# A change to a kernel

A Trainium2 kernel in raw Bass. Each change is traced through the code before it is run; then its result is given, and at the end why.

## The inputs

From the reference program:

~~~python
D_MODEL = 1024
BATCH = 1
SEQ = 512
DEPTH = 2
CHUNK = 64
MEM_LEN = 256
SGU_BLOCK = 128
A_GROUPS = 4
A_WIDTH = D_MODEL // 2
A_GROUP_DIM = A_WIDTH // A_GROUPS
POOL_WINDOWS = (2, 4, 8, 16)
B_WIDTH = D_MODEL // 2
B_GROUP_DIM = B_WIDTH // len(POOL_WINDOWS)
C_WIDTH = D_MODEL
CONV_K = 3
XATTN_HEADS = 4
XATTN_HEAD_DIM = D_MODEL // XATTN_HEADS
D_FF = ((8 * D_MODEL // 3 + 127) // 128) * 128
FFN_CONV_K = 3
LN_EPS = 1e-5
DEEPNORM_ALPHA = (2 * DEPTH) ** 0.25
DEEPNORM_BETA = (8 * DEPTH) ** -0.25
N_EVEN = (DEPTH + 1) // 2
N_ODD = DEPTH // 2
DEPTH_2 = 1
HEAD_DIM = 64
D_RWKV = 512
D_ATT = 512
D_MIX = D_RWKV + D_ATT
N_RWKV_HEADS = D_RWKV // HEAD_DIM
N_ATT_HEADS = D_ATT // HEAD_DIM
LORA_W = 64
LORA_A = 64
N_LEFT_CHUNKS = 8
BAND = (N_LEFT_CHUNKS + 1) * CHUNK
REL_CLIP = 128
N_REL = CHUNK + REL_CLIP
RMS_EPS = 1e-6
GN_EPS = 64e-5
D_SHIFT = 4 * D_RWKV + LORA_W + LORA_A
D_IN = D_SHIFT + 4 * D_ATT
_drawn_inputs = setup_inputs
def setup_inputs(seed=0):
    out = dict(first_inputs(seed))
    for name, value in second_inputs(seed + 1).items():
        if name != "x":
            out[name + "_2"] = value
    return out
def setup_inputs(seed=0):
    import zlib
    import numpy as np
    out = dict(_drawn_inputs(seed))
    spreads = {}
    factors = {'sgu_ln_g': 7.416,
     'sgu_ln_b': 8.0,
     'sgu_b': 2.964,
     'ffn_conv_b': 8.0,
     'b_ada_2': 4.616,
     'w2_2': 5.457,
     'k_k_2': 39.01,
     'k_a_2': 6.187,
     'lnx_g_2': 4.535,
     'lnx_b_2': 26.996,
     'q_norm_g_2': 8.0,
     'k_norm_g_2': 8.0,
     'rel_bias_2': 6.832}
    for name, (base, spread) in spreads.items():
        noise = np.random.default_rng([zlib.crc32(name.encode()), seed]).standard_normal(out[name].shape)
        drawn = base * np.exp(spread * noise) if base else spread * noise
        out[name] = jnp.asarray(drawn.astype(out[name].dtype))
    for name, factor in factors.items():
        out[name] = (out[name] * factor).astype(out[name].dtype)
    return out
~~~

## The kernel

This version passes the check below. Parts that the changes do not touch are left out, as marked.

~~~python
from contextlib import ExitStack
import concourse.bass as bass
from concourse import mybir
F = mybir.dt.float32
FR = mybir.dt.float32r
ALU = mybir.AluOpType
ACT = mybir.ActivationFunctionType
AX = mybir.AxisListType
P = 128
D = 1024
T = 512
DFF = 2816
ALPHA = 4.0 ** 0.25
NR = 4
NH = 5
# ... lines 16 to 31 left out
    def up(self, *names):
        self.n += self.step
        for name in names:
            self.values[name] = self.n
        self.latest[self.engine] = (self.sem, self.n)
        return self.sem, self.step
    def at(self, name):
        return self.sem, 1 if self.counted is None else self.counted[name]
class Banks:
# ... lines 41 to 43 left out
    def take(self, name):
        i = self.idle.pop(0)
        self.former[name], self.holder[i], self.place[name] = self.holder.get(i), name, i
        return self.tiles[i]
    def back(self, *names):
        self.idle += [self.place[name] for name in names]
    def tile(self, name):
        return self.tiles[self.place[name]]
    def vacant(self, name):
        old = self.former[name]
        if old is None or self.counted is None:
            return []
        return [self.counted[old]]
    def empties(self, name, sig, *events):
        got = sig.up(*events)
        self.values[name] = (sig.sem, sig.n)
        return got
def build(nc, I, out):
    with ExitStack() as ctx:
        def sb(name, shape, dt=F):
            return ctx.enter_context(nc.sbuf_tensor(name, shape, dt))
        XR = sb("XR", [P, 4, D])
        RAW = [sb(f"RAW{i}", [P, 2, 512]) for i in range(NR)]
        GB = sb("GB", [P, 2048])
# ... lines 68 to 72 left out
        SCR = sb("SCR", [P, 3136])
        CST = sb("CST", [P, 144])
        VEC = sb("VEC", [P, 384])
        SM = sb("SM", [P, 256])
        with ExitStack() as operands:
            XH, XL = [operands.enter_context(nc.sbuf_tensor(name, [P, 8, T], FR)) for name in ("XH", "XL")]
# ... lines 79 to 82 left out
        VH, VL = [[sb(f"{name}{i}", [P, 2, 512]) for i in range(NH)] for name in ("VH", "VL")]
        LAST = sb("LAST", [P, 4096])
        PS = [ctx.enter_context(nc.psum_tensor(f"ps{i}", [P, 512], F)) for i in range(8)]
# ... lines 86 to 92 stand in the diff
        def semaphore(name):
            if name not in sems:
# ... lines 95 to 97 left out
        for engines in (None, nc):
            latest, sigs = {}, {}
            def sig(name, engine, step=1):
                if name not in sigs:
                    sigs[name] = Sig(semaphore(name), step, engine, latest, counted and counted[0][name])
# ... lines 103 to 109 stand in the diff
                counted = ({k: s.values for k, s in sigs.items()}, ps.values)
            else:
                block = ctx.enter_context(nc.Block())
                block.tensor(runs[0])
                block.vector(runs[1])
                block.scalar(runs[2])
# ... lines 116 to 122 stand in the diff
    stats = SM[:, 64:112].rearrange("p (t j s) -> p t j s", t=4, j=2)
    mv = SM[:, 112:120].rearrange("p (t s) -> p t s", s=2)
    vr, rs = SM[:, 120:124], SM[:, 124:128]
    def big(off, n, a=None):
        v = BIG[:, off:off + n]
        return v if a is None else v.rearrange("p (a b) -> p a b", a=a)
# ... lines 129 to 207 left out
        w_panels(("in2", name), "w_in_2", 4 * j - 3 * (j > 1), n // 128)
    for b in range(2):
# ... lines 210 to 217 stand in the diff
        return RAW[raw_of[i]]
    def halves_of(i):
        return WH[half_of[i]], WL[half_of[i]]
# ... lines 221 to 223 left out
    w_hi, w_lo = sig("w_hi", "A"), sig("w_lo", "V")
    gemm, turn = sig("gemm", "PE"), sig("turn", "PE")
    x_hi, x_lo = sig("x_hi", "A"), sig("x_lo", "V")
    cst_in, vec_in = sig("cst_in", "dma", 16), sig("vec_in", "dma", 16)
    mem_in = [sig(f"mem_in{q}", "dma", 16) for q in range(2)]
    x_in = [sig(f"x_in{i}", "dma", 16) for i in range(5)]
# ... lines 230 to 236 stand in the diff
    ln_v, ln_g = sig("ln_v", "V"), sig("ln_g", "G")
    mix_pe, mix_a, mix_v, mix_g = sig("mix_pe", "PE"), sig("mix_a", "A"), sig("mix_v", "V"), sig("mix_g", "G")
# ... lines 239 to 246 left out
    def hi_to(e, n):
        while made["hi"] < min(n, n_chunks):
            i = made["hi"]
            w = chunks[i][1]
            e.wait_ge(*w_in[raw_of[i]].at(i))
            if before(half_of, i) is not None:
                e.wait_ge(*gemm.at(("used", before(half_of, i))))
            if half_of[i] > 2 and i >= n_out2:
                e.wait_ge(*x_lo.at(("y2", 7)))
            e.activation(halves_of(i)[0][:, :, 0:w], raw(i)[:, :, 0:w], ACT.Copy).then_inc(*w_hi.up(i))
            made["hi"] += 1
    def lo_to(e, n):
        while made["lo"] < min(n, n_chunks):
            i = made["lo"]
            w = chunks[i][1]
            wh, wl = halves_of(i)
            e.wait_ge(*w_hi.at(i))
            e.tensor_tensor(wl[:, :, 0:w], raw(i)[:, :, 0:w], wh[:, :, 0:w].bitcast(F),
                            ALU.subtract).then_inc(*w_lo.up(i))
            made["lo"] += 1
# ... lines 267 to 282 left out
    def mm3(e, o, lh, ll, rh, rl, start, stop):
        e.matmul(o, lh, rh, start=start, stop=False)
        e.matmul(o, lh, rl, start=False, stop=False)
        return e.matmul(o, ll, rh, start=False, stop=stop)
    def xa_x(kt, t):
        return XH[:, kt, 128 * t:128 * t + 128], XL[:, kt, 128 * t:128 * t + 128]
    def gemm_t(e, stage, nm, ntok=T, side=None, ready=None, order=(0, 1, 2, 3)):
        i0 = first[stage]
        bs = [ps.take((stage, m)) for m in range(nm)]
        for c in range(4):
            i = i0 + c
            wh, wl = halves_of(i)
            e.wait_ge(*w_lo.at(i))
            if ready and c == 0:
                for kt in range(2):
                    e.wait_ge(*ready(x_hi, kt))
                    for m in range(nm):
                        ms = slice(128 * m, 128 * m + 128)
                        if kt == 0:
                            for w in ps.vacant((stage, m)):
                                e.wait_ge(*w)
                        e.matmul(bs[m][:, 0:ntok], wh[:, kt, ms], XH[:, kt, 0:ntok], start=kt == 0, stop=False)
                        e.matmul(bs[m][:, 0:ntok], wl[:, kt, ms], XH[:, kt, 0:ntok], start=False, stop=False)
                    e.wait_ge(*ready(x_lo, kt))
                    for m in range(nm):
                        r = e.matmul(bs[m][:, 0:ntok], wh[:, kt, 128 * m:128 * m + 128], XL[:, kt, 0:ntok], start=False,
                                     stop=False)
                r.then_inc(*gemm.up(("used", i)))
                continue
            for m in range(nm):
                if c == 0:
                    for w in ps.vacant((stage, m)):
                        e.wait_ge(*w)
                for k in range(2):
                    kt = 2 * c + k
                    if ready and m == 0:
                        e.wait_ge(*ready(x_lo, kt))
                    ms = slice(128 * m, 128 * m + 128)
                    r = mm3(e, bs[m][:, 0:ntok], wh[:, k, ms], wl[:, k, ms], XH[:, kt, 0:ntok], XL[:, kt, 0:ntok],
                            kt == 0, kt == 7)
                    if kt == 7:
                        r.then_inc(*gemm.up((stage, m), *[("used", i)] * (m == nm - 1)))
                    elif m == nm - 1 and k == 1:
                        r.then_inc(*gemm.up(("used", i)))
                if side and m == 1:
                    side()
            if side:
                side()
        ps.back(*[(stage, m) for m in order[:nm]])
# ... lines 332 to 362 left out
        bs = [ps.take(("kvv", l, n, t)) for t in range(2)]
# ... lines 364 to 393 left out
        i0 = first[stage]
        bs = [ps.take((stage, m)) for m in range(nm)]
        for half in range(2):
# ... lines 397 to 423 left out
    def gemm_n(e, stage, xs, nc4, nt=4, final=None, ready=None, side=None):
        i0 = first[stage]
        bs = [ps.take((stage, t)) for t in range(nt)]
        cut = nc4 - 4 if final else nc4
        def part(c, t):
            i = i0 + c
            wh, wl = halves_of(i)
# ... lines 431 to 469 left out
    def turn_act(e, n, t, hi=XH, halves=(0, 1)):
        for q in halves:
            e.wait_ge(*turn.at((n, t, q)))
            e.activation(hi[:, 4 * q:4 * q + 4, 128 * t:128 * t + 128], k4(ps.tile((n, t, q))[:, :]),
                         ACT.Copy).then_inc(*x_hi.up((n, t, q)))
    def turn_dve(e, n, t, hi=XH, lo=XL, halves=(0, 1)):
        for q in halves:
            e.wait_ge(*x_hi.at((n, t, q)))
            e.tensor_tensor(lo[:, 4 * q:4 * q + 4, 128 * t:128 * t + 128], k4(ps.tile((n, t, q))[:, :]),
                            hi[:, 4 * q:4 * q + 4, 128 * t:128 * t + 128].bitcast(F),
# ... lines 480 to 486 stand in the diff
    vt = big(2048, 2048, 4)
    ca = SM[:, 188:196]
    cc = VEC[:, vcol["c"]:vcol["c"] + 8]
    def x_part(i):
        return slice(i, i + 1) if i < 2 else slice(2 * i - 2, 2 * i)
    def mem_part(q):
        return slice(4 * q, 4 * q + 4)
    def x_hi_act(e, i):
        e.wait_ge(*x_in[i].at("x"))
        e.activation(XH[:, x_part(i), :], xt[:, x_part(i), :], ACT.Copy).then_inc(*x_hi.up(("x", i)))
    def x_lo_dve(e, i):
        e.wait_ge(*x_hi.at(("x", i)))
        e.tensor_tensor(XL[:, x_part(i), :], xt[:, x_part(i), :], XH[:, x_part(i), :].bitcast(F),
                        ALU.subtract).then_inc(*x_lo.up(("x", i)))
    def v0_hi_act(e, k):
        e.wait_ge(*v0_in[k].at("w"))
        e.activation(WH[half_of[0]][:, k, :], RAW[0][:, k, :], ACT.Copy).then_inc(*w_hi.up(("v0", k), *[0] * k))
# ... lines 504 to 509 left out
    def v_pe(e):
        n, i0 = ("ab", "v"), first["ab", "v"]
        bs = [ps.take((n, t)) for t in range(4)]
        for k in range(2):
            xh, xl = [[x[:, k, 128 * t:128 * t + 128] for t in range(4)] for x in (XH, XL)]
            wh, wl = [w[:, k, :] for w in halves_of(i0)]
# ... lines 516 to 529 left out
        for c in range(1, 4):
            wh, wl = halves_of(i0 + c)
# ... lines 532 to 544 left out
        for _ in range(5):
            e.matmul(ps.tiles[7][:, 0:256], zero[:, 0:128], zero, start=True, stop=True)
        v_pe(e)
        keys_pe(e, 0, 0, ready=lambda kt: x_lo.at(("mem", kt // 4)))
        keys_pe(e, 0, 1, 2, 3, 4, 5, 6)
    def start_act(e):
# ... lines 551 to 558 left out
        for q in range(2):
            e.wait_ge(*mem_in[q].at("mem"))
            e.activation(MH[:, mem_part(q), :], memt[:, mem_part(q), :], ACT.Copy).then_inc(*x_hi.up(("mem", q)))
# ... lines 562 to 566 left out
        for n in range(7):
            hi_to(e, first["kvk", 0, n] + NH)
# ... lines 569 to 577 stand in the diff
        for k in range(2):
            x_lo_dve(e, k)
# ... lines 580 to 585 left out
        for q in range(2):
            e.wait_ge(*x_hi.at(("mem", q)))
            e.tensor_tensor(ML[:, mem_part(q), :], memt[:, mem_part(q), :], MH[:, mem_part(q), :].bitcast(F),
                            ALU.subtract).then_inc(*x_lo.up(("mem", q)))
        lo_to(e, 3 + NH)
        for t in range(4):
# ... lines 592 to 594 left out
            if t:
                lo_to(e, 3 + t + NH)
        e.memset(wmT[64:128, :, 0:64], 0.0).then_inc(*mix_v.up("wmT"))
        lo_to(e, first["kvk", 0, 6] + NH)
        e.wait_ge(*vec_in.at("vec"))
        e.wait_ge(*c_a.at("tanh"))
# ... lines 601 to 609 stand in the diff
    def start_pool(e):
        e.wait_ge(*mem_in[1].at("mem"))
        e.dma_start(lg, I["sgu_ln_g"][0].partition_broadcast(P)).then_inc(*mixw_in.up())
        e.dma_start(lb, I["sgu_ln_b"][0].partition_broadcast(P)).then_inc(*mixw_in.up())
        e.dma_start(wmT, I["sgu_w_t"]).then_inc(*mixw_in.up())
        e.dma_start(sgb, I["sgu_b"][0].partition_broadcast(P)).then_inc(*mixw_in.up())
        e.dma_start(pw, I["pool_w"][0].rearrange("g c d -> c g d")).then_inc(*mixw_in.up("mixw"))
        e.dma_start(VEC[:, :], I["vec"]).then_inc(*vec_in.up("vec"))
# ... lines 618 to 638 left out
    def norm_g_dve(e, x, n, t, nstat, g, loaded):
        e.wait_ge(*latest["V"])
        e.bn_aggr(mv[:, t, :], stats[:, t, 0:nstat, :]).then_inc(*ln_v.up((n, t, "aggr")))
        e.wait_ge(*ln_v.at((n, t, "aggr")))
        e.wait_ge(*loaded)
        e.scalar_tensor_tensor(out=x, in0=x, scalar=mv[:, t, 0:1], in1=g, op0=ALU.subtract,
                               op1=ALU.mult).then_inc(*ln_v.up((n, t, "g")))
# ... lines 646 to 928 left out
    def cross_act(e, l, turned):
# ... lines 930 to 969 left out
        def scores(h):
            i = h % 3
            for tp in range(2):
# ... lines 973 to 976 left out
                for t in (2 * tp, 2 * tp + 1):
                    r = e.activation(Pm[i][:, t, :], v[:, t % 2, :], ACT.Exp, scale=0.0625, bias=mx[:, i, t:t + 1],
                                     accum_out=sm[:, i, t:t + 1])
# ... lines 980 to 990 left out
        def values(h):
            for d in range(2):
                e.wait_ge(*xa_pe.at(("pv", l, h, d)))
                e.activation(XH[:, 2 * h + d, :], ps.tile(("pv", l, h, d))[:, :], ACT.Copy).then_inc(
# ... lines 995 to 1003 left out
        for h in range(1, 4):
            if h < 3:
# ... lines 1006 to 1013 stand in the diff
        def keys(h):
            e.wait_ge(*xa_a.at(("kh", l, h)))
            e.tensor_tensor(Kl[h], KT[:, 2 * h:2 * h + 2, :], Kh[h].bitcast(F), ALU.subtract).then_inc(*xa_v.up(("kl", l, h)))
        def memory(h):
            c = slice(256 * h, 256 * h + 256)
            e.wait_ge(*xa_a.at(("vh", l, h, 1)))
            e.tensor_tensor(Vl[:, :, c], VT[:, :, c], Vh[:, :, c].bitcast(F), ALU.subtract).then_inc(
                *xa_v.up(("vl", l, h, 0), ("vl", l, h, 1)))
        def memory_new(n):
            c = slice(256 * n, 256 * n + 256)
            for t in range(2):
                e.wait_ge(*xa_a.at(("vh", l, n, t)))
                e.tensor_tensor(Vl[:, t, c], ps.tile(("kvv", l, n, t))[:, 0:256], Vh[:, t, c].bitcast(F),
                                ALU.subtract).then_inc(*ps.empties(("kvv", l, n, t), xa_v, ("vl", l, n, t)))
# ... lines 1028 to 1079 left out
    mod = SM[:, 148:172]
# ... lines 1081 to 1118 left out
    def ada_gate_dve(e):
        e.wait_ge(*ada_pe.at(5))
        e.tensor_tensor(mod[:, 16:24], VEC[:, vcol["ba"] + 16:vcol["ba"] + 24], ps.tile(("ada", 4))[:, 0:8],
                        ALU.add).then_inc(*ps.empties(("ada", 4), ada_v, ("mod", 5)))
# ... lines 1123 to 1242 left out
        e.tensor_tensor(hT[:, j, :], gc[i], ps.tile((("up", l, nb), i))[:, :], ALU.mult).then_inc(
            *ps.empties((("up", l, nb), i), ffn_v, ("h", l, j)))
# ... lines 1245 to 1252 left out
    def token_sums(e, l, k):
        pair_of, last = token_place(l)
# ... lines 1255 to 1263 left out
        e.tensor_tensor(s3, a11, a21, ALU.subtract).then_inc(*ffn_v.up())
        e.wait_ge(*latest["V"])
        e.tensor_tensor(a21, a21, a22, ALU.subtract).then_inc(*ffn_v.up(("s1", l, k)))
        e.wait_ge(*latest["V"])
        e.tensor_tensor(s2, a21, a11, ALU.subtract).then_inc(*ffn_v.up())
        e.wait_ge(*latest["V"])
        e.tensor_tensor(last, a12, s2, ALU.add).then_inc(*ffn_v.up(("s", l, k)))
    def token_out(e, l, k):
        pair_of, last = token_place(l)
        e.wait_ge(*ffn_v.at(("s", l, k)))
        e.dma_start(d_tok[l][k][:, 0:512], pair_of).then_inc(*tok_out.up())
        e.dma_start(d_tok[l][k][:, 512:768], last).then_inc(*tok_out.up((l, k)))
    def token_in(e, l, i):
        name, k = LOADED[i]
# ... lines 1278 to 1284 stand in the diff
        if name == "B":
            e.wait_ge(*tok_out.at((l, k)))
            e.dma_start(ring[i % 3], d_tok[l][k][:, 0:512]).then_inc(*tok_in[i % 3].up((l, i)))
        else:
            e.wait_ge(*tok_out.at((l, 10)))
            e.dma_start(ring[i % 3][:, 0:256 * pair(k)].rearrange("p (k n) -> p k n", n=256),
                        d_tok[l][2 * k:2 * k + pair(k), :, 512:768].rearrange("k p n -> p k n")).then_inc(
# ... lines 1292 to 1337 left out
        elif name in "BD":
# ... lines 1339 to 1389 left out
    def down_pe(e, l):
        n, i0 = ("ffn", l), first["ffn", l]
# ... lines 1392 to 1397 left out
        def ready(m):
            e.wait_ge(*x_lo.at(("item", l, m)))
        def product(key, m, at, i, k, start, stop):
            wh, wl = halves_of(i)
            xh, xl = operand(m, at)
            return mm3(e, ps.tile(key)[:, :], xh, xl, wh[:, k, :], wl[:, k, :], start, stop)
# ... lines 1404 to 1420 left out
        def part(name, q, u):
            i, m, key = i0 + FAST.index((name, q)), ITEMS.index((name.upper(), q)), ("down", l, {"c": 2, "d": 3, "e": 4}[name], u)
            if u == 0:
                e.wait_ge(*w_lo.at(i))
# ... lines 1425 to 1432 left out
            names = [key] * (q == 5) + [("used", i)] * u
            if names:
                r.then_inc(*gemm.up(*names))
        def behind(t):
# ... lines 1437 to 1442 stand in the diff
        ps.back(("down", l, 2, 0), ("down", l, 2, 1))
        for name in "de":
# ... lines 1445 to 1458 left out
    def down_act(e, l):
        n, i0 = ("ffn", l), first["ffn", l]
# ... lines 1461 to 1466 left out
        for s in range(34):
            if s == 20:
                for u in range(2):
                    e.wait_ge(*gemm.at(("down", l, 1, u)))
                    e.activation(U[u], ps.tile(("down", l, 1, u))[:, :], ACT.Copy).then_inc(
# ... lines 1472 to 1475 left out
        if l == 0:
            hi_to(e, i0 + 36 + NH)
            rows_ln_act(e, n, i0 + 36)
            return
# ... lines 1480 to 1492 stand in the diff
        def x(t, j):
            return XR[:, t, 512 * j:512 * j + 512]
# ... lines 1495 to 1498 left out
        def add(p, t, j):
            key = ("down", l, p, t % 2)
# ... lines 1501 to 1506 stand in the diff
                e.wait_ge(*ln_v.at((n, "x12", u)))
                add(3, t, 1)
                stats_of(t, 1)
            else:
                e.wait_ge(*gemm.at(("down", l, 4, u)))
# ... lines 1512 to 1518 stand in the diff
            item_lo(e, l, m)
        for s in range(34):
            for u in range(2):
# ... lines 1522 to 1529 left out
                if s == 22:
                    e.wait_ge(*ln_v.at((n, "sum", u)))
                    e.wait_ge(*gemm.at(("down", l, 5, u)))
                    e.tensor_tensor(Y[u], ps.tile(("down", l, 5, u))[:, :], U[u], ALU.subtract).then_inc(
# ... lines 1534 to 1565 left out
        row_end(0)
        lo_to(e, i0 + 35 + NH)
        row(1)
        if l:
# ... lines 1570 to 1586 stand in the diff
        turn_dve(e, n, 0)
        row(2)
        turn_dve(e, n, 1)
        lo_to(e, i0 + 37 + NH)
        row_end(2)
# ... lines 1592 to 1595 left out
    s1, ss, rq = SM[:, 172:180], SM[:, 180:184], SM[:, 184:188]
    xn = big(0, 4096, 4)
    rms_a, rms_v, rms_g = sig("rms_a", "A"), sig("rms_v", "V"), sig("rms_g", "G")
    def square_act(e, t):
# ... lines 1600 to 1606 stand in the diff
    def xn_dve(e, t):
        e.wait_ge(*rms_g.at(t))
        e.tensor_scalar(xn[:, t, :], XR[:, t, :], rq[:, t:t + 1], None, ALU.mult).then_inc(*rms_v.up(("xn", t)))
    def rms_pool(e, t):
        e.wait_ge(*rms_a.at(("sq", t)))
        e.tensor_scalar(ss[:, t:t + 1], ss[:, t:t + 1], 1.0 / D, 1e-6, ALU.mult, ALU.add).then_inc(*rms_g.up(("ms", t)))
        e.wait_ge(*rms_g.at(("ms", t)))
        e.tensor_tensor(rq[:, t:t + 1], ss[:, t:t + 1], nhalf[:, 0:1], ALU.pow).then_inc(*rms_g.up(t))
    def early_pool(e):
# ... lines 1616 to 1626 stand in the diff
        return x.rearrange("p (a b) -> p a b", a=4)
    def flat(x):
        return x[:, :, :].rearrange("p a b -> p (a b)")
    h_pe, h_a, h_v = sig("h_pe", "PE"), sig("h_a", "A"), sig("h_v", "V")
    p2_pe, p2_a, p2_v, p2_g = sig("p2_pe", "PE"), sig("p2_a", "A"), sig("p2_v", "V"), sig("p2_g", "G")
# ... lines 1632 to 1634 left out
    cb_in, sm_in = sig("cb_in", "dma", 16), sig("sm_in", "dma", 16)
    hs = [SCR[:, 512 * i:512 * i + 512] for i in range(4)]
    R, K, Vt = v4(B[4]), v4(B[5]), v4(L[0])
    GS = [SCR[:, 1536 + 512 * i:2048 + 512 * i] for i in range(3)]
# ... lines 1639 to 1715 stand in the diff
    Sb = [(L[1] if i < 4 else GB)[:, 512 * (i % 4):512 * (i % 4) + 512] for i in range(8)]
    am, asum = SM[:, 132:140], SM[:, 140:148]
    sq = [[B[4][:, 512 * j:512 * j + 512] for j in range(2)], [L[3][:, 512 * j:512 * j + 512] for j in range(2)]]
    ssq = [SM[:, 220:252], SM[:, 96:128]]
# ... lines 1720 to 1760 left out
                e.tensor_scalar(ssq[i], ssq[i], 1.0 / 64, 1e-6, ALU.mult, ALU.add).then_inc(*at_v.up(("ms", i)))
# ... lines 1762 to 1783 left out
        ready = []
# ... lines 1785 to 1841 left out
    def att_act_run(e):
        def scores(n):
            i = n % 8
            e.wait_ge(*at_v.at(("max", n)))
            for j, k in enumerate((n, n + 1)):
                s = Sb[k % 8][:, 0:128 * (att_of(k)[1] + 1)]
                e.activation(s, s, ACT.Exp, bias=am[:, i + j:i + j + 1],
                             accum_out=asum[:, i + j:i + j + 1]).then_inc(*at_a.up(("e", k)))
# ... lines 1850 to 1858 left out
    def att_dve_run(e):
# ... lines 1860 to 1888 left out
        def values(j):
# ... lines 1890 to 1894 left out
            e.wait_ge(*p2_v.at(("ag", j)))
            e.scalar_tensor_tensor(out=sga[j], in0=sga[j], scalar=0.5, in1=ps.tile(("av", j))[:, :], op0=ALU.mult,
# ... lines 1897 to 1905 stand in the diff
    omu = SM[:, 64:81]
    HOME = {name: [x[:, m, :] for m in range(4)] for name, x in (("r", R), ("k", K), ("v", Vt))}
# ... lines 1908 to 1912 left out
    def shift_act(e, name, m):
        j, key = MU[name] + m, (("in2", name), m)
        e.wait_ge(*p2_v.at("omu"))
# ... lines 1916 to 1918 left out
        e.activation(HOME[name][m], ps.tile(key)[:, :], ACT.Copy, scale=omu[:, j:j + 1]).then_inc(
# ... lines 1920 to 1937 left out
    def bank_before(name, c):
# ... lines 1939 to 1941 left out
        if c == 0 and n and BESIDE[n - 1] not in ROWS:
# ... lines 1943 to 1949 stand in the diff
        next(run)
# ... lines 1951 to 1956 left out
    def silu_act(e, m):
        if m:
            e.wait_ge(*p2_v.at(("gated", m - 1)))
        e.wait_ge(*p2_v.at(("g", m)))
        e.activation(GS[2], GS[m % 2], ACT.Tanh, scale=0.5).then_inc(*p2_a.up(("g", m)))
    def silu_dve(e, m):
        e.wait_ge(*p2_a.at(("g", m)))
        e.scalar_tensor_tensor(out=GS[m % 2], in0=GS[2], scalar=1.0, in1=GS[m % 2], op0=ALU.add,
                               op1=ALU.mult).then_inc(*p2_v.up(("gated", m)))
# ... lines 1966 to 2099 left out
    def prep_pe(e):
# ... lines 2101 to 2105 left out
        def lora(m):
            for half in range(2):
                p = slice(64 * half, 64 * half + 64)
                b = bank(("lora", m, half))
                e.matmul(b[:, :], w2a2[p, 128 * m:128 * m + 128], wd[p, :], start=True, stop=True).then_inc(
# ... lines 2111 to 2116 stand in the diff
        yield
        b = bank("kn")
# ... lines 2119 to 2135 left out
    def prep_act(e):
# ... lines 2137 to 2142 left out
        for mp in range(2):
# ... lines 2144 to 2146 left out
            for m in (2 * mp, 2 * mp + 1):
                for half, dst in ((0, LW), (1, TA)):
                    e.wait_ge(*pr_pe.at(("lora", m, half)))
                    e.activation(dst[:, m, :], ps.tile(("lora", m, half))[:, :], ACT.Tanh, scale=0.5,
                                 bias=hv[:, 4 * half + m:4 * half + m + 1]).then_inc(
# ... lines 2152 to 2155 left out
        for m in range(4):
            e.wait_ge(*pr_a.at(("lora", m, 1)))
            e.activation(X0[:, m, :], TA[:, m, :], ACT.Identity, scale=hka[:, m:m + 1],
                         bias=oka[:, m:m + 1]).then_inc(*pr_a.up(("x0", m)))
# ... lines 2160 to 2255 left out
                e.tensor_tensor(B[2], B[5], B[2], ALU.mult).then_inc(*pr_v.up("kt"))
# ... lines 2257 to 2285 left out
    def b3(key, at=0, n=4):
# ... lines 2287 to 2537 left out
            e.tensor_tensor(Y0[t][pp, 0:256], Y0[t][pp, 0:256], ps.tile(("by", c))[pp, 0:256], ALU.add).then_inc(*st_v.up())
            e.tensor_tensor(Y0[t][pp, 256:512], Y0[t][pp, 256:512], ps.tile(("by", c))[other, 256:512],
                            ALU.add).then_inc(*ps.empties(("by", c), st_v, ("y", c)))
# ... lines 2541 to 2584 left out
                e.tensor_reduce(gs, NV[t].rearrange("p (h n) -> p h n", n=64), AX.X, ALU.add).then_inc(*nm_v.up(("sq", t)))
# ... lines 2586 to 2678 left out
        cs = slice(512 * j, 512 * j + 512)
# ... lines 2680 to 2682 left out
        key, cs = (("out2", j), t), slice(512 * j, 512 * j + 512)
# ... lines 2684 to 2771 left out
    def out_part_pe(e, t, c):
        b = ps.tile((("out2", 0), t)) if c else ps.take((("out2", 0), t))
        i = n_out2 + c
        wh, wl = halves_of(i)
# ... lines 2776 to 2806 left out
    def vector(e):
# ... lines 2808 to 2810 left out
        for l in range(2):
            if l:
                c_dve(e, ("ffn", 0))
                out_ln_dve(e, ("mix", 1))
            cross_dve(e, l, ("mix", l))
# ... lines 2816 to 2822 stand in the diff
        ab_act(e)
        out_ln_act(e, ("mix", 0))
# ... lines 2825 to 2834 left out
    def gpsimd(e):
# ... lines 2836 to 2838 left out
        for l in range(2):
            for name, after, g, b in (("mix", "xa", "ln_xa_g", "ln_xa_b"), ("xa", "ffn", "ln_ffn_g", "ln_ffn_b"),
# ... lines 2841 to 2855 left out
                if (name, l) == ("ffn", 1):
                    early_pool(e)
# ... lines 2858 to 2866 stand in the diff
                    e.wait_ge(*ln_v.at(((name, l), 3)))
                    load_gb(e, (after, k), I[g][k], I[b][k])
# ... lines 2869 to 2916 left out
    up = inputs["ffn_w_up"].reshape(2, 4, 2, P, 2, 11, 256).transpose(0, 5, 1, 3, 2, 4, 6)
# ... lines 2918 to 2935 left out
def constants():
    import numpy as np
    cst = np.zeros((128, 144), np.float32)
# ... lines 2939 to 2944 left out
    cb = np.zeros((128, 1312), np.float32)
# ... lines 2946 to 2952 left out
    cb[:, 640:768] = t[:, None] // 64 == t[None, :] // 64
    for m in range(4):
        for p in range(2):
            cb[64 * p:64 * p + 64, 768 + 8 * m + 2 * m + p] = 1
# ... lines 2957 to 2963 stand in the diff
    from concourse import mybir as _mybir
    from concourse.bass_utils import run_bass_kernel_spmd as _run
    nc = _bacc.Bacc("TRN2", target_bir_lowering=False, num_devices=1)
    arrays, I = {}, {}
    for name in _INS:
        arrays[name] = _np.ascontiguousarray(inputs[name])
    inputs = {name: _np.asarray(a) for name, a in inputs.items()}
    arrays.update(panels_of(inputs))
    arrays["x_t"] = panels(inputs["x"][0].T, T, 0).reshape(4, P, 1024).transpose(1, 0, 2).reshape(P, 8 * T)
    arrays["mem_t"] = panels(inputs["mem"][0].T, 256, 0).transpose(1, 0, 2).reshape(P, 2048)
# ... lines 2974 to 2980 stand in the diff
    o = nc.dram_tensor("out0", (1, 512, 1024), F, kind="ExternalOutput").ap()
    build(nc, I, o)
    r = _run(nc, [arrays], core_ids=[0])
    return r.results[0]["out0"]
~~~

## The check

Each version is built for the chip and then run in the instruction-level simulator with its race detector on. The run must end, and the outputs must be finite and agree with the reference within bounds. A version can fail by a data race, a semaphore race, a deadlock, NaN or inf, wrong values, a read of memory that it has not written, or a refusal by the build. The simulator fills memory that was never written with NaN and refuses most reads of bytes that still belong to an earlier tile.

## Change 1, to the kernel above

~~~diff
--- before.py
+++ after.py
@@ -86,7 +86,6 @@
         d_x = nc.dram_tensor("spill_x", (P, 4096), F, kind="Internal").ap()
         d_g = nc.dram_tensor("spill_g", (P, 2048), F, kind="Internal").ap()
         d_b = nc.dram_tensor("spill_b", (P, 2048), F, kind="Internal").ap()
-        d_rel = nc.dram_tensor("rel_padded", (8, 384), F, kind="Internal").ap()
         d_sum = [nc.dram_tensor(f"weight_sums{l}", (11, P, 4, 512), F, kind="Internal").ap() for l in range(2)]
         d_tok = [nc.dram_tensor(f"token_sums{l}", (11, P, 768), F, kind="Internal").ap() for l in range(2)]
         sems = {}
@@ -103,7 +102,7 @@
                 return sigs[name]
             ps = Banks(PS, counted and counted[1])
             runs = programs(nc, I, out, sig, ps, latest, XR, XH, XL, RAW, WH, WL, VH, VL, MH, ML, GB, BIG, BIGR, LATE, LATER, LAST, SCR, SCRR,
-                            CST, VEC, SM, d_x, d_g, d_b, d_rel, d_sum, d_tok)
+                            CST, VEC, SM, d_x, d_g, d_b, d_sum, d_tok)
             if engines is None:
                 for run in runs:
                     run(blank)
@@ -116,7 +115,7 @@
                 block.gpsimd(runs[3])
                 block.sync(runs[4])
 def programs(nc, I, out, sig, ps, latest, XR, XH, XL, RAW, WH, WL, VH, VL, MH, ML, GB, BIG, BIGR, LATE, LATER, LAST, SCR, SCRR, CST,
-             VEC, SM, d_x, d_g, d_b, d_rel, d_sum, d_tok):
+             VEC, SM, d_x, d_g, d_b, d_sum, d_tok):
     ident = CST[:, 0:128]
     invc = CST[:, 128:144]
     nhalf = SM[:, 0:32]
@@ -210,8 +209,9 @@
         w_panels(("out2", b), "w_out_2", 4 * b)
     n_chunks = len(chunks)
     n_in2, n_out2 = first["in2", "k"], first["out2", 0]
-    raw_of = [i % NR for i in range(n_in2)] + [i % 3 for i in range(n_chunks - n_in2)]
-    half_of = [(i + 1) % NH for i in range(n_in2)] + [i % 3 for i in range(n_out2 - n_in2)] + [0, 1, 2, 0, 1, 3, 4, 2]
+    raw_of = [i % NR for i in range(n_in2 + 4)] + [i % 3 for i in range(4, n_chunks - n_in2)]
+    half_of = [(i + 1) % NH for i in range(n_in2)] + [(n_in2 + j + 4) % NH for j in range(4)]
+    half_of += [i % 3 for i in range(4, n_out2 - n_in2)] + [0, 1, 2, 0, 1, 3, 4, 2]
     def before(places, i):
         return max((j for j in range(i) if places[j] == places[i]), default=None)
     def raw(i):
@@ -230,7 +230,7 @@
     v0_in = [sig(f"v0_in{k}", "dma", 16) for k in range(2)]
     xr_in = sig("xr_in", "dma", 16)
     gb_in, mixw_in = sig("gb_in", "dma", 16), sig("mixw_in", "dma", 16)
-    rel_in, rel_out, early_in = [sig(n, "dma", 16) for n in ("rel_in", "rel_out", "early_in")]
+    early_in, bias_in = sig("early_in", "dma", 16), sig("bias_in", "dma", 16)
     ada_in = [sig(f"ada_in{i}", "dma", 16) for i in range(4)]
     kv_out = sig("kv_out", "A")
     start_v = sig("start_v", "V")
@@ -480,7 +480,6 @@
                             ALU.subtract).then_inc(*ps.empties((n, t, q), x_lo, (n, t, q)))
     xt, memt, zero = big(0, 4096, 8), big(7264, 2048, 8), big(9312, 256)
     KT, VT = late(0, 2048, 8), late(2048, 2048, 2)
-    rp = big(11500, 384)[0:8, :]
     wmT = big(9824, 512, 4)
     lg, lb = SCR[:, 0:512], SCR[:, 512:1024]
     sgb, pw = big(10336, 512, 4), big(10848, 512, 4)
@@ -569,9 +568,6 @@
             keys_act(e, 0, n)
         e.wait_ge(*vec_in.at("vec"))
         e.activation(ca, cc, ACT.Tanh, scale=0.5).then_inc(*c_a.up("tanh"))
-        e.dma_start(rp[:, 127:319], I["rel_rev"]).then_inc(*rel_in.up("rel"))
-        e.wait_ge(*start_v.at("rel"))
-        e.dma_start(d_rel, rp).then_inc(*rel_out.up("rel"))
     def start_dve(e):
         e.memset(zero, 0.0).then_inc(*start_v.up("zero"))
         e.memset(nhalf, -0.5).then_inc(*start_v.up("nhalf"))
@@ -601,9 +597,6 @@
         e.tensor_scalar(ca, ca, 0.5, 0.5, ALU.mult, ALU.add).then_inc(*start_v.up("half"))
         e.wait_ge(*start_v.at("half"))
         e.tensor_tensor(ca, ca, cc, ALU.mult).then_inc(*start_v.up("silu"))
-        e.wait_ge(*rel_in.at("rel"))
-        e.tensor_copy(rp[:, 0:127], rp[:, 127:128].broadcast_to([8, 127])).then_inc(*start_v.up())
-        e.tensor_copy(rp[:, 319:384], rp[:, 318:319].broadcast_to([8, 65])).then_inc(*start_v.up("rel"))
     def load_gb(e, name, g, b):
         e.dma_start(GB[:, 0:D], g.partition_broadcast(P)).then_inc(*gb_in.up())
         e.dma_start(GB[:, 1024:1024 + D], b.partition_broadcast(P)).then_inc(*gb_in.up(name))
@@ -1006,8 +999,6 @@
                 turns(h + 1)
             values(h)
     def cross_dve(e, l, turned):
-        if l == 0:
-            e.wait_ge(*rel_out.at("rel"))
         lo_to(e, first["kvk", l, 6 if l else 7] + 1)
         turn_dve(e, turned, 2)
         turn_dve(e, turned, 3)
@@ -1278,7 +1269,6 @@
         if i >= 3:
             e.wait_ge(*x_lo.at(("item", l, ITEMS.index(LOADED[i - 3]))))
         elif l == 0:
-            e.wait_ge(*rel_out.at("rel"))
             e.wait_ge(*xa_pe.at(("pv", 0, 3, 1)))
         else:
             e.wait_ge(*xa_pe.at(("pv", 1, 3, 1)))
@@ -1437,6 +1427,8 @@
             if l == 0:
                 e.wait_ge(*ln_v.at((n, t)))
                 turn_pe(e, n, t)
+            elif t:
+                h_turn_pe(e, 0)
         for q in range(6):
             for u in range(2):
                 part("c", q, u)
@@ -1480,13 +1472,10 @@
         hi_to(e, n_in2)
         square_act(e, 0)
         xn_act(e, 0)
+        hi_to(e, n_in2 + 1)
+        square_act(e, 1)
         hi_to(e, n_in2 + 2)
-        square_act(e, 1)
-        square_act(e, 2)
-        for m in (0, 1, 3):
-            bias_act(e, m)
         xn_act(e, 1)
-        square_act(e, 3)
     def down_dve(e, l):
         n, i0 = ("ffn", l), first["ffn", l]
         limit = n_in2 if l else n_chunks
@@ -1501,6 +1490,9 @@
             e.tensor_tensor(x(t, j), x(t, j), ps.tile(key)[:, :], ALU.add).then_inc(*ps.empties(key, ln_v, (n, t, j)))
             e.wait_ge(*ln_v.at((n, t, j)))
         def row(t):
+            row_in(t)
+            norm_g_dve(e, XR[:, t, :], n, t, 2, GB[:, 0:1024], gb_in.at(n))
+        def row_in(t):
             u = t % 2
             if t < 2:
                 e.wait_ge(*gemm.at(("down", l, 3, u)))
@@ -1512,7 +1504,6 @@
                 e.wait_ge(*ln_v.at((n, "x21", u)))
                 add(4, t, 0)
                 stats_of(t, 0)
-            norm_g_dve(e, XR[:, t, :], n, t, 2, GB[:, 0:1024], gb_in.at(n))
         def row_end(t):
             norm_b_dve(e, XR[:, t, :], n, t, GB[:, 1024:2048])
         for m in (4, 5, 6, 7):
@@ -1570,17 +1561,28 @@
             e.wait_ge(*ada_v.at(("mod", 3)))
             e.scalar_tensor_tensor(out=s1, in0=mod[:, 8:16], scalar=1.0, in1=VEC[:, vcol["ng"]:vcol["ng"] + 8],
                                    op0=ALU.add, op1=ALU.mult).then_inc(*rms_v.up("s1"))
-            for t in range(2, 4):
-                row(t)
-                if t == 2:
-                    row_end(1)
-                else:
-                    bias_dve(e, 2)
-                    ada_gate_dve(e)
-                row_end(t)
+            row_end(1)
             lo_to(e, n_in2 + 1)
+            row(2)
+            lo_to(e, n_in2 + 2)
+            row_in(3)
+            ada_gate_dve(e)
+            h_low_dve(e, 0, 0)
+            norm_g_dve(e, XR[:, 3, :], n, 3, 2, GB[:, 0:1024], gb_in.at(n))
+            row_end(2)
+            h_low_dve(e, 0, 1)
+            row_end(3)
+            lo_to(e, n_in2 + 3)
             xn_dve(e, 2)
+            h_low_dve(e, 0, 2)
             xn_dve(e, 3)
+            h_low_dve(e, 0, 3)
+            lo_to(e, n_in2 + 4)
+            for j in range(4):
+                h_affine_dve(e, 1, 2 * j)
+                if j:
+                    h_low_dve(e, 1, j - 1)
+            h_low_dve(e, 1, 3)
             return
         lo_to(e, i0 + 36 + NH)
         row_end(1)
@@ -1600,7 +1602,7 @@
         e.wait_ge(*ln_v.at((("ffn", 1), t)))
         if t:
             e.wait_ge(*rms_a.at(("sq", t - 1)))
-        e.activation(SCR[:, 0:1024], XR[:, t, :], ACT.Square, accum_out=ss[:, t:t + 1]).then_inc(*rms_a.up(("sq", t)))
+        e.activation(big(4096, 1024), XR[:, t, :], ACT.Square, accum_out=ss[:, t:t + 1]).then_inc(*rms_a.up(("sq", t)))
     def xn_act(e, t):
         e.wait_ge(*rms_g.at(t))
         e.activation(xn[:, t, :], XR[:, t, :], ACT.Copy, scale=rq[:, t:t + 1]).then_inc(*rms_a.up(("xn", t)))
@@ -1616,11 +1618,7 @@
         e.wait_ge(*gemm.at(("used", first["ffn", 1] + 3)))
         e.wait_ge(*x_lo.at(("item", 1, ITEMS.index(("D", 3)))))
         e.dma_start(w2a2[0:64, :], I["w2_2"][0]).then_inc(*early_in.up())
-        e.dma_start(w2a2[64:128, :], I["a2_2"][0]).then_inc(*early_in.up())
-        e.wait_ge(*rel_out.at("rel"))
-        e.dma_start(L[3].rearrange("p (h k) -> p h k", h=8),
-                    bass.AP(tensor=d_rel.tensor, offset=0, ap=[[1, 128], [384, 8], [1, 256]])).then_inc(*early_in.up())
-        e.dma_start(exch, I["cstd"]).then_inc(*early_in.up("early"))
+        e.dma_start(w2a2[64:128, :], I["a2_2"][0]).then_inc(*early_in.up("early"))
     B = [big(2048 * i, 2048) for i in range(6)]
     L = [late(2048 * i, 2048) for i in range(4)]
     def v4(x):
@@ -1639,77 +1637,94 @@
     wd, w2a2 = L[2][:, 0:512], L[2][:, 512:1024]
     qtok, ktok = [L[3][:, 512 * t:512 * t + 512] for t in range(4)], [VL[3 + t // 2][:, t % 2, :] for t in range(4)]
     va, sga = ktok, [L[0][:, 0:512], L[0][:, 512:1024], RAW[3][:, 0, :], RAW[3][:, 1, :]]
-    exch = SCR[:, 2600:2728]
     def bias(h, at, to):
         return flat(VH[3 + h // 4])[:, 256 * (h % 4) + at:256 * (h % 4) + to]
+    def h_bank(half, j):
+        return ps.tile(("h", half, j))[:, :].rearrange("p (k n) -> p k n", k=2)
+    def h_turn_pe(e, t):
+        half = t // 2
+        if t % 2 == 0:
+            for j in range(4):
+                ps.take(("h", half, j))
+        e.wait_ge(*(rms_a if t < 2 else rms_v).at(("xn", t)))
+        for k in range(8):
+            if t % 2 == 0 and k % 2 == 0:
+                for w in ps.vacant(("h", half, k // 2)):
+                    e.wait_ge(*w)
+            r = e.transpose(h_bank(half, k // 2)[:, k % 2, 128 * (t % 2):128 * (t % 2) + 128], xn[:, t, 128 * k:128 * k + 128], ident)
+            if t % 2 and k % 2:
+                r.then_inc(*h_pe.up((half, k // 2)))
+        if t % 2:
+            ps.back(*[("h", half, j) for j in range(4)])
     def h_rows_pe(e):
-        e.wait_ge(*early_in.at("early"))
-        for m in range(4):
-            b = ps.take(("bias", m))
-            for w in ps.vacant(("bias", m)):
-                e.wait_ge(*w)
-            e.matmul(b[:, :], exch, L[3][:, 512 * m:512 * m + 512], start=True, stop=True).then_inc(*p2_pe.up(("bias", m)))
-        ps.back(*[("bias", m) for m in range(4)])
         ada_gate_pe(e)
-        for k in range(8):
-            ps.take(("h", k))
-        again = {(1, 7): 6, (3, 7): 10}
-        for t in range(4):
-            e.wait_ge(*(rms_a if t < 2 else rms_v).at(("xn", t)))
-            for k in range(8):
-                if t == 0:
-                    for w in ps.vacant(("h", k)):
-                        e.wait_ge(*w)
-                for _ in range(1 + again.get((t, k), 0)):
-                    r = e.transpose(ps.tile(("h", k))[:, 128 * t:128 * t + 128], xn[:, t, 128 * k:128 * k + 128], ident)
-                if t == 3:
-                    r.then_inc(*h_pe.up(k))
-        ps.back(*[("h", k) for k in range(8)])
-    def bias_act(e, m):
-        e.wait_ge(*p2_pe.at(("bias", m)))
-        e.activation(VH[3 + m // 2][:, m % 2, :], ps.tile(("bias", m))[:, :], ACT.Copy).then_inc(
-            *ps.empties(("bias", m), p2_a, ("bias", m)))
-    def bias_dve(e, m):
-        e.wait_ge(*p2_pe.at(("bias", m)))
-        e.tensor_copy(VH[3 + m // 2][:, m % 2, :], ps.tile(("bias", m))[:, :]).then_inc(
-            *ps.empties(("bias", m), p2_v, ("bias", m)))
+        h_turn_pe(e, 1)
+        n, i0 = ("in2", "k"), n_in2
+        bs = [ps.take((n, m)) for m in range(4)]
+        for half in range(2):
+            cs = slice(256 * half, 256 * half + 256)
+            for c in range(4):
+                wh, wl = halves_of(i0 + c)
+                if half == 0:
+                    e.wait_ge(*w_lo.at(i0 + c))
+                e.wait_ge(*x_lo.at(("h2", half, c)))
+                for m in range(4):
+                    if half == 0 and c == 0:
+                        for w in ps.vacant((n, m)):
+                            e.wait_ge(*w)
+                    ms = slice(128 * m, 128 * m + 128)
+                    for k in range(2):
+                        kt = 2 * c + k
+                        r = mm3(e, bs[m][:, cs], wh[:, k, ms], wl[:, k, ms], XH[:, kt, cs], XL[:, kt, cs], kt == 0, kt == 7)
+                    if half and c == 3:
+                        r.then_inc(*gemm.up((n, m), *[("used", i0 + c)] * (m == 3)))
+                if half and c < 3:
+                    r.then_inc(*gemm.up(("used", i0 + c)))
+                if half == 0 and c >= 2:
+                    h_turn_pe(e, c)
+        ps.back(*[(n, m) for m in range(4)])
+    def h_pair(j):
+        return hs[j].rearrange("p (k n) -> p k n", k=2)
+    def h_affine_act(e, half, k):
+        j = k // 2
+        e.wait_ge(*h_pe.at((half, j)))
+        if half:
+            e.wait_ge(*x_lo.at(("h2", 0, j)))
+            e.wait_ge(*h_v.at(2 * j))
+        r = e.activation(h_pair(j)[:, k % 2, :], h_bank(half, j)[:, k % 2, :], ACT.Identity, scale=s1[:, k:k + 1], bias=mod[:, k:k + 1])
+        if half or k % 2:
+            r.then_inc(*ps.empties(("h", half, j), h_a, (half, k)))
+        else:
+            r.then_inc(*h_a.up((half, k)))
+    def h_affine_dve(e, half, k):
+        j = k // 2
+        e.wait_ge(*h_pe.at((half, j)))
+        e.wait_ge(*x_lo.at(("h2", 0, j)))
+        e.tensor_scalar(h_pair(j)[:, k % 2, :], h_bank(half, j)[:, k % 2, :], s1[:, k:k + 1], mod[:, k:k + 1], ALU.mult,
+                        ALU.add).then_inc(*h_v.up(k))
+    def h_high_act(e, half, j):
+        e.wait_ge(*h_a.at((half, 2 * j + 1)))
+        e.activation(XH[:, 2 * j:2 * j + 2, 256 * half:256 * half + 256], h_pair(j), ACT.Copy).then_inc(*x_hi.up(("h2", half, j)))
+    def h_low_dve(e, half, j):
+        o = slice(256 * half, 256 * half + 256)
+        e.wait_ge(*x_hi.at(("h2", half, j)))
+        e.tensor_tensor(XL[:, 2 * j:2 * j + 2, o], h_pair(j), XH[:, 2 * j:2 * j + 2, o].bitcast(F),
+                        ALU.subtract).then_inc(*x_lo.up(("h2", half, j)))
     def h_rows_act(e):
+        e.wait_ge(*rms_v.at("s1"))
+        for j in range(4):
+            h_affine_act(e, 0, 2 * j)
+            h_affine_act(e, 0, 2 * j + 1)
+            h_high_act(e, 0, j)
+            if j == 0:
+                hi_to(e, n_in2 + 3)
+            if j in (1, 2):
+                square_act(e, j + 1)
+        hi_to(e, n_in2 + 4)
         e.dma_start(d_x, XR[:, :, :].rearrange("p a b -> p (a b)")).then_inc(*spx.up("x"))
-        e.wait_ge(*rms_v.at("s1"))
-        def affine(k):
-            e.wait_ge(*h_pe.at(k))
-            if k >= 4:
-                e.wait_ge(*x_lo.at(("h2", k - 4)))
-            e.activation(hs[k % 4], ps.tile(("h", k))[:, :], ACT.Identity, scale=s1[:, k:k + 1],
-                         bias=mod[:, k:k + 1]).then_inc(*ps.empties(("h", k), h_a, k))
-        for k in range(8):
-            if k % 2 == 0:
-                affine(k + 1)
-            e.wait_ge(*(h_a if k % 2 else h_v).at(k))
-            e.activation(XH[:, k, :], hs[k % 4], ACT.Copy).then_inc(*x_hi.up(("h2", k)))
-            if k == 1:
-                hi_to(e, n_in2 + 3)
-    def h_rows_dve(e):
-        def low(k):
-            e.wait_ge(*x_hi.at(("h2", k)))
-            e.tensor_tensor(XL[:, k, :], hs[k % 4], XH[:, k, :].bitcast(F), ALU.subtract).then_inc(*x_lo.up(("h2", k)))
-        e.wait_ge(*rel_out.at("rel"))
-        e.wait_ge(*rms_v.at("s1"))
-        e.wait_ge(*rms_a.at(("sq", 3)))
-        def affine(k):
-            e.wait_ge(*h_pe.at(k))
-            if k >= 4:
-                e.wait_ge(*x_lo.at(("h2", k - 4)))
-            e.tensor_scalar(hs[k % 4], ps.tile(("h", k))[:, :], s1[:, k:k + 1], mod[:, k:k + 1], ALU.mult,
-                            ALU.add).then_inc(*ps.empties(("h", k), h_v, k))
-        affine(0)
-        affine(2)
-        for k in range(8):
-            low(k)
-            if k in (0, 2):
-                affine(k + 4)
-            if k in (1, 3):
-                lo_to(e, n_in2 + 2 + k // 2)
+        for j in range(4):
+            h_affine_act(e, 1, 2 * j + 1)
+            h_high_act(e, 1, j)
     qTa, kTa = v4(B[4]), v4(L[3])
     xr = XR[:, :, :].rearrange("p a b -> p (a b)")
     PTa = [v4(xr[:, 2048 * i:2048 * i + 2048]) for i in range(2)]
@@ -1897,9 +1912,11 @@
                                    op1=ALU.mult).then_inc(*ps.empties(("av", j), at_v, ("y", j)))
         yield from att_turns(scores, normed, nothing, values)
     def mask_pool(e):
-        e.wait_ge(*p2_a.at(("bias", 3)))
-        e.wait_ge(*p2_v.at(("bias", 2)))
+        e.wait_ge(*gemm.at(("used", n_in2 + 3)))
         for i in range(2):
+            e.dma_start(VH[3 + i][:, :, :], I["bias_t"].rearrange("p (i a n) -> p i a n", i=2, a=2)[:, i]).then_inc(*bias_in.up(i))
+        for i in range(2):
+            e.wait_ge(*bias_in.at(i))
             e.memset(VH[3 + i][0:64, :, :].rearrange("p a (b k) -> p (a b) k", k=256)[:, :, 192:256],
                      -1e30).then_inc(*p2_g.up("bias"))
     MU = {"r": 0, "k": 4, "v": 8, "g": 12, "w": 16}
@@ -1943,7 +1960,6 @@
             return BESIDE[n - 1], 3
         return None
     def dense_pe(e, run, norm, late, closing):
-        gemm_t(e, ("in2", "k"), 4, ready=lambda x, kt: x.at(("h2", kt)))
         gemm_c(e, ("in2", "w"), 1)
         sums = key_sums_pe(e)
         next(sums)
@@ -2111,6 +2127,7 @@
                     *pr_pe.up(("lora", m, half)))
                 ps.back(("lora", m, half))
         yield
+        e.wait_ge(*early_in.at("early"))
         e.wait_ge(*p2_a.at("wd"))
         lora(0)
         lora(1)
@@ -2816,7 +2833,6 @@
             out_ln_dve(e, ("xa", l))
             up_dve(e, l, ("xa", l))
             down_dve(e, l)
-        h_rows_dve(e)
         second_dve(e)
     def scalar(e):
         start_act(e)
@@ -2858,9 +2874,10 @@
                 last = (name, l) == ("ffn", 1)
                 for t in range(4):
                     norm_pool(e, (name, l), t)
-                    if last and t != 1:
-                        rms_pool(e, max(t - 1, 0))
+                    if last and t < 2:
+                        rms_pool(e, t)
                 if last:
+                    rms_pool(e, 2)
                     rms_pool(e, 3)
                 k = l + (after == "mix")
                 if k < 2:
@@ -2957,7 +2974,11 @@
             cb[2 * m + p, 800 + 128 * m + 64 * p:800 + 128 * m + 64 * p + 64] = 1
     cc = np.ones(512, np.float32)
     cc[0::64] = 0
-    return {"cst": cst, "cstb": cb, "cstc": cc, "cstd": np.ascontiguousarray(np.eye(128, dtype=np.float32)[::-1])}
+    return {"cst": cst, "cstb": cb, "cstc": cc}
+def bias_of(rel):
+    import numpy as np
+    places = np.clip(191 + np.arange(128)[:, None] - np.arange(256)[None, :], 0, 191)
+    return np.ascontiguousarray(rel[:, places].transpose(1, 0, 2).reshape(128, 2048))
 def kernel(**inputs):
     import numpy as _np
     import concourse.bacc as _bacc
@@ -2974,7 +2995,7 @@
     arrays.update({name: _np.ascontiguousarray(arrays[name]) for name in ("x_t", "mem_t")})
     arrays["sgu_w_t"] = _np.ascontiguousarray(inputs["sgu_w"][0].transpose(2, 0, 1))
     arrays["vec"] = columns_of(inputs)
-    arrays["rel_rev"] = _np.ascontiguousarray(inputs["rel_bias_2"][0, :, ::-1])
+    arrays["bias_t"] = bias_of(inputs["rel_bias_2"][0])
     arrays.update(constants())
     for name, a in arrays.items():
         I[name] = nc.dram_tensor(name, a.shape, _mybir.dt.from_np(a.dtype), kind="ExternalInput").ap()
~~~

### Trace

1. The hunks, in order.
   - `d_rel` goes from `build` and `programs`.
   - `raw_of` and `half_of` are rewritten for the first four `in2` chunks.
   - `rel_in` and `rel_out` go; `bias_in` comes, one DMA semaphore with step 16.
   - `rp`, its DMAs, its copies and the waits on `rel_out` go.
   - `down_pe` calls `h_turn_pe(e, 0)` for l = 1.
   - `down_act` and `down_dve` get a new tail; `row` is split into `row_in` plus `norm_g_dve`.
   - `square_act` scratch moves from SCR to `big(4096, 1024)`.
   - `early_pool` drops the relative-bias and `exch` loads.
   - `h_rows_pe`, `h_rows_act` and the DVE part are rebuilt in two token halves; four PSUM banks `("h", half, j)` hold two k each.
   - `mask_pool` loads `bias_t` into VH[3] and VH[4] by two DMAs on `bias_in`.
   - `dense_pe` loses its first `gemm_t`; `prep_pe` gains the wait on `early_in`.
   - Pool order of `rms_pool` changes; the host builds `bias_t`.

2. Slots. Chunk n_in2+j takes half slot (n_in2+j+4)%5. An earlier chunk i has slot (i+1)%5, so j=0 replaces n_in2-2, j=1 n_in2-1, j=2 n_in2-5, j=3 n_in2-4. `hi_to` waits on `gemm.at(("used", before(half_of, i)))`, computed from the new list. Lengths: n_in2 + 4 + (n_out2-n_in2-4) + 8 equals the old total, and `raw_of` gives n_in2+4 plus n_chunks-n_in2-4. No stale slot.

3. Can the engines block each other at the tail? PE in `behind(1)` waits on `rms_a` xn 0. ACT reaches `xn_act(e, 0)` after `hi_to(e, n_in2)` and `square_act(e, 0)`, before any wait on chunk n_in2. Pool runs norm 0, rms 0, norm 1, rms 1. rms 1 needs sq 1, which needs `row_end(1)`; on DVE that stands before `lo_to(e, n_in2 + 1)` and row 2. sq 1 also stands behind ACT's `hi_to(e, n_in2 + 1)`, which needs a used chunk of the down stage that PE supplies after `xn_act(e, 0)`. No cycle shows there; where `behind` is called is left out.

4. Middle trip. DVE `h_low_dve(e, 0, 0)` waits on x_hi (h2,0,0). ACT makes it after h_pe (0,0), which needs `h_turn_pe(e, 1)`, hence xn 1, hence rms 1. `row_in(3)` and `ada_gate_dve` come first on DVE, so banks of pass 4 and of ada are emptied. ACT's `square_act(e, 2)` after j=1 needs `row_end(2)`, which DVE issues before `h_low_dve(e, 0, 1)`. `square_act(e, 3)` after j=2 needs `row_end(3)`, before xn 2. PE at c=2 needs x_lo (h2,0,2) and then xn 2; DVE does xn 2 earlier. Last trip: `h_turn_pe(e, 3)` signals h_pe (1,j), DVE `h_affine_dve(e, 1, 0)` follows, ACT odd k waits on `h_v.at(2 * j)`. The chain ends.

5. Bank sharing in half 1. DVE reads column half 0 of bank ("h",1,j) and ACT reads half 1 of the same bank. The Trainium skill's PSUM page says that reads by two engines of one bank and quadrant collide. `e.wait_ge(*h_v.at(2 * j))` puts ACT after DVE, and the bank is released by ACT's odd instruction. Closed.

6. Accumulation in the k product. Each `bs[m]` takes columns 0:256 for kt 0..7, then 256:512 with start at kt 0. Start clears bits of the bank, not data, and the first half is finished by then. Four k banks plus four h banks make eight, the limit. What is idle in `behind(1)` is left out.

7. hs reuse: does half 1 overwrite hs[j] while half 0 is read? Both writers wait on `x_lo.at(("h2", 0, j))`, the last reader, which itself waited on x_hi. XH is overwritten only after h_pe, which follows all of the down matmuls on PE, whose matmuls complete in program order by the TensorE page of the Trainium skill. Closed.

8. `square_act` scratch at BIG 4096:5120. xn ends at 4096, so they do not overlap. Who last used those bytes in the ffn is in lines left out; nothing printed shows a clash.

9. `norm_g_dve` for t=3 now waits on `latest["V"]`, which is the x_lo of `h_low_dve(e, 0, 0)`. That is a later instruction of the same DVE queue than the stats. ScalarE and VectorE queues are strict FIFO, so nothing points to a fault here.

10. `mask_pool`. First loop, i=0: `dma_start(VH[3]...)` with `bias_in.up(0)`, value 16. i=1: `dma_start(VH[4]...)` with `bias_in.up(1)`, value 32. No wait stands between them. Second loop, i=0: `e.wait_ge(*bias_in.at(0))`, that is bias_in >= 16; then `memset` on VH[3][0:64]. i=1 waits for 32.
    Question: can 16 be reached without the first DMA? Both are in flight when the wait is tested, and both add 16 to the same semaphore. The DMA page of the Trainium skill states that two DMAs in flight sharing a semaphore let a wait for the first pass early, since increments of the second fill the count, and that completion is not FIFO. So the second DMA's 16, or a mix such as 10 + 6, meets the wait. The memset may then run while DMA 0 still writes VH[3], and DMA 0 could overwrite the -1e30 mask.

11. Does another line order the two? The only wait ahead is `gemm.at(("used", n_in2 + 3))`, before both. The other groups differ: `mixw_in` is up'd five times but the printed name belongs to the last, and `early_in` is waited at its last value. `mem_in`, `x_in` and `v0_in` have one semaphore per part, and `ada_in` one per buffer. `bias_in` is the one new semaphore with a wait at an intermediate total while a later increment is outstanding.

12. `bias_of`: place 191+p-k clipped to 0..191 over 8 heads gives [128, 2048]; head h lands in VH[3+h//4], as `bias` reads it. Removed `rel_out` waits guarded only removed bytes. `early_in` is now waited in `prep_pe` before `w2a2` is read.

13. Forecast. The data flow of the halves closes in the printed lines. The wait for 16 on `bias_in` can be met by either of two unordered increments on every schedule, since both DMAs are always issued before it; the possible overlap on VH[3] follows from it. A semaphore race is expected first.

Verdict before the run: it fails with a semaphore race (chance of passing: 10 in 100).

### Result

The version failed with a semaphore race.

~~~text
SemaphoreRace: Pool (I-17835) waits for semaphore $125 bias_in >= 16, which can be met by Pool (I-17832) (incremented it to 16) and also by Pool (I-17833) (incremented it to 32): on hardware the wait may pass after either.
~~~

## Trying a fix

Step 10 found this: both `mask_pool` loads raise $125 `bias_in`, I-17832 to 16 and I-17833 to 32, while the wait for 16 before the first memset can count either. Each part needs its own semaphore, as `mem_in` has, keeping both loads in flight.

~~~diff
--- before.py
+++ after.py
@@ -231,5 +231,5 @@
     xr_in = sig("xr_in", "dma", 16)
     gb_in, mixw_in = sig("gb_in", "dma", 16), sig("mixw_in", "dma", 16)
-    early_in, bias_in = sig("early_in", "dma", 16), sig("bias_in", "dma", 16)
+    early_in, bias_in = sig("early_in", "dma", 16), [sig(f"bias_in{i}", "dma", 16) for i in range(2)]
     ada_in = [sig(f"ada_in{i}", "dma", 16) for i in range(4)]
     kv_out = sig("kv_out", "A")
@@ -1915,7 +1915,7 @@
         e.wait_ge(*gemm.at(("used", n_in2 + 3)))
         for i in range(2):
-            e.dma_start(VH[3 + i][:, :, :], I["bias_t"].rearrange("p (i a n) -> p i a n", i=2, a=2)[:, i]).then_inc(*bias_in.up(i))
+            e.dma_start(VH[3 + i][:, :, :], I["bias_t"].rearrange("p (i a n) -> p i a n", i=2, a=2)[:, i]).then_inc(*bias_in[i].up(i))
         for i in range(2):
-            e.wait_ge(*bias_in.at(i))
+            e.wait_ge(*bias_in[i].at(i))
             e.memset(VH[3 + i][0:64, :, :].rearrange("p a (b k) -> p (a b) k", k=256)[:, :, 192:256],
                      -1e30).then_inc(*p2_g.up("bias"))
~~~

Each wait for 16 now has exactly one DMA that can meet it, so each memset follows the load of its own VH tile. The patch adds one semaphore, while the change had removed `rel_in` and `rel_out`, so the total should not exceed that of the passing version. The remaining risk is a second fault in the rebuilt tail that the first one hid, above all where buffers are reused in left-out lines. Chance of passing: 85 in 100.

The patched version passed the check.

The run confirms that the race on `bias_in` is gone and that no other fault showed in the simulator; the patched version was not run on a chip. The patch cures the fault: each load has its own count. It gives up no overlap, since both loads stay in flight and the first memset need not wait for the second load. The price is one more semaphore. The printed lines show no other place to mend.

## Why change 1 failed

The rule is on the Trainium skill's DMA page: completion is not FIFO, and two DMAs in flight on one semaphore let a wait for the first pass early. Before the change, compute instructions of ScalarE and VectorE filled these tiles, and `mask_pool` waited for `("bias", 3)` and `("bias", 2)` on their separate semaphores.

The result on a chip could be harmed: the memset of `VH[3][0:64]` could run before the first load has landed, and the load could then overwrite the -1e30 mask. That harm is not run.

The trace in hindsight. The forecast was right. Steps 10 and 11 decided it and hold.

On step 9, `bn_aggr` for t=3 waits on the x_lo of `h_low_dve(e, 0, 0)`, a later instruction of the same in-order queue than the stats, so a semaphore wait and not queue order alone stands between them.

Steps 3, 6 and 8 rested on left-out lines; the pass of the patched version settles them for the simulator.

To carry over. When a wait for at least a count covers only part of the increments of its semaphore, check each increment that it does not count. Such an increment is safe when it is ordered after the wait, or after the increments that the wait counts; two DMAs issued before the wait with no wait between them give neither order.
